# A change to a kernel

A Trainium2 kernel in raw Bass. Each change is traced through the code before it is run; then its result is given, and at the end why.

## The inputs

From the reference program:

~~~python
D_MODEL = 1024
BATCH = 1
SEQ = 256
DEPTH = 1
PLE_DIM = 256
MOBA_HEADS = 8
MOBA_HEAD_DIM = D_MODEL // 16
MOBA_WIDTH = MOBA_HEADS * MOBA_HEAD_DIM
MOBA_BLOCK = 256
MOBA_TOPK = 3
MOBA_Q_CHUNK = 64
RET_HEADS = 4
RET_HEAD_DIM = D_MODEL // 8
RET_WIDTH = RET_HEADS * RET_HEAD_DIM
RET_CHUNK = 256
MIX_WIDTH = MOBA_WIDTH + RET_WIDTH
IN_PROJ_WIDTH = 3 * MOBA_WIDTH + 4 * RET_WIDTH
SEQ_PAD_MULTIPLE = 256
D_FF = 2816
CONV_WIDTH = 3
RMS_EPS = 1e-6
GN_EPS = 1e-5
CHUNK = 64
EPS = 1e-6
ROPE_THETA = 10000.0
A_HEADS = 8
A_DK = 64
A_DV = 64
CONV_K = 4
B_HEADS = 8
B_KV_HEADS = 2
B_HD = 64
IDX_HEADS = 8
IDX_HD = 64
TOPK_MAX = 256
N_GROUPS = 4
EXPERTS_PER_GROUP = 4
N_EXPERTS = N_GROUPS * EXPERTS_PER_GROUP
TOPK_IN_GROUP = 2
D_EXPERT = 256
A_QK_W = A_HEADS * A_DK
A_V_W = A_HEADS * A_DV
B_Q_W = B_HEADS * B_HD
B_KV_W = B_KV_HEADS * B_HD
CONV_W = 2 * A_QK_W + A_V_W
D_IN = sum(n for _, n in IN_SPLITS)
_drawn_inputs = setup_inputs
def setup_inputs(seed=0):
    out = dict(first_inputs(seed))
    for name, value in second_inputs(seed + 1).items():
        if name != "x":
            out[name + "_2"] = value
    return out
def setup_inputs(seed=0):
    import zlib
    import numpy as np
    out = dict(_drawn_inputs(seed))
    spreads = {}
    factors = {'ret_norm': 3.156,
     'conv_b': 2.995,
     'ple_norm': 20.898,
     'b_gate_2': 8.0,
     'a_norm_g_2': 13.444,
     'b_router_group_2': 40.295,
     'b_router_expert_2': 20.314,
     'final_norm_g_2': 8.005,
     'norm2_g_2': 3.646}
    for name, (base, spread) in spreads.items():
        noise = np.random.default_rng([zlib.crc32(name.encode()), seed]).standard_normal(out[name].shape)
        drawn = base * np.exp(spread * noise) if base else spread * noise
        out[name] = jnp.asarray(drawn.astype(out[name].dtype))
    for name, factor in factors.items():
        out[name] = (out[name] * factor).astype(out[name].dtype)
    return out
~~~

## The kernel

This version passes the check below. Parts that the changes do not touch are left out, as marked.

~~~python
from contextlib import ExitStack
import numpy as np
import concourse.bass as bass
from concourse import mybir
from concourse.alu_op_type import AluOpType as ALU
F32 = mybir.dt.float32
F32R = mybir.dt.float32r
I32 = mybir.dt.int32
ACT = mybir.ActivationFunctionType
AX_X = mybir.AxisListType.X
P = 128
S = 256
NT = S // P
D = 1024
KD = D // P
HD = 64
# ... lines 17 to 24 left out
QUARTER = 1024
RING = 6
LEAD = 4
# ... lines 28 to 38 left out
B_PLE_DOWN = B_FFN_LAST + 1
B_PLE_GATE = B_PLE_DOWN + 1
B_AZ = B_PLE_GATE + 2
B_IQ = B_AZ + 1
B_KV = B_IQ + 1
B_BQ = B_KV + 1
B_AQ = B_BQ + 1
B_GATES = B_AQ + 3
B_PROJ = B_GATES + 4
B_WOUT2 = B_PROJ + 2
B_MOE = B_WOUT2 + 2
N_BLOCKS = B_MOE
N_QUARTERS = 4 * N_BLOCKS
N_HALVES = 2 * N_BLOCKS
GROUPS = 4
GROUP_EXPERTS = N_EXPERTS // GROUPS
TILES = 2
SLOTS = TILES * P
EXPERTS = ((0, 0), (1, 0), (1, 1), (1, 2), (1, 3), (0, 1), (3, 0), (2, 0), (2, 1), (3, 1), (0, 2), (3, 2), (2, 2), (2, 3),
           (3, 3), (0, 3))
UNITS = [(s, t) for s, (rank, _) in enumerate(EXPERTS) for t in range(NT if rank == 0 else 1)]
LAST_UNIT = len(UNITS) - 1
STEPS = [(n_, q) for q in range(4) for n_ in range(2)] + [(n_, q) for n_ in range(2) for q in (4, 5)]
for n_ in range(2, len(UNITS)):
    STEPS += [(n_, q) for q in range(4)] + [(n_ - 1, q) for q in (4, 5) if n_ > 2]
STEPS += [(LAST_UNIT, 4), (LAST_UNIT, 5)]
STREAM = list(dict.fromkeys((UNITS[n_][0], q) for n_, q in STEPS))
SLOT_HALVES = len(STREAM) // 2
# ... lines 67 to 72 stand in the diff
    return STEPS.index((n, q))
def streamed(n, q):
    return STREAM.index((UNITS[n][0], q))
def first_use(j):
    return min(i for i, (n, q) in enumerate(STEPS) if streamed(n, q) == j)
def last_use(j):
    return max(i for i, (n, q) in enumerate(STEPS) if streamed(n, q) == j)
RELEASES = sorted(range(len(STREAM)), key=last_use)
def heir_of(j):
    return RELEASES[j - W_RING]
def place_of(j):
    return j if j < W_RING else place_of(heir_of(j))
def split_steps():
    steps = []
    for j in range(len(STREAM)):
        if j < W_RING:
            steps.append(max(first_use(j) - 4, FREE_STEP * (j >= 8), 0))
        else:
            assert heir_of(j) < j
            steps.append(max(steps[-1] + 1, last_use(heir_of(j)) + 2))
        assert j < 4 or steps[-1] + 2 <= first_use(j)
    return steps
SPLIT_AT = split_steps()
def slot_tile(n):
    return {1: 0, 2: 1, 3: 1}.get(EXPERTS[UNITS[n][0]][0])
def turn_step(n):
    if n < 2:
        return step_of(0, 4 + n)
    return step_of(n + 1, 2) if n < LAST_UNIT else step_of(n - 1, 5)
# ... lines 102 to 112 left out
def weight_stream(a):
# ... lines 114 to 116 left out
    for first, width in ((base, ret), (0, moba)):
        for i in range(2):
            qs += feature_block(w1[:, first + i * width:first + (i + 1) * width])
        qs += token_block(w1[:, first + 2 * width:first + 3 * width])
# ... lines 121 to 135 left out
    for name, n in (("a_q", 512), ("a_k", 512), ("a_v", 512), ("a_z", 512), ("small", 16), ("b_q", 512), ("b_k", 128),
                    ("b_v", 128), ("i_q", 512), ("i_k", 64), ("i_w", 8), ("gate_a", D), ("gate_b", D)):
# ... lines 138 to 158 left out
    router = np.concatenate([a["w_router_group_2"][0], a["w_router_expert_2"][0]], axis=1)
    smalls = [w.reshape(KD, P, -1).transpose(1, 0, 2).reshape(P, -1) for w in (small, router)]
# ... lines 161 to 166 left out
def delta_slots():
    first, second = [("decay", 0), ("begin", 0)], [("decay", 1), ("begin", 1)]
    first += [(stage, 0) for stage in STAGES]
# ... lines 170 to 172 left out
    return first + second + [("old", 2), ("new", 2), ("old", 3), ("new", 3)]
# ... lines 174 to 260 left out
def program(nc, weights, smalls, x_in, p_in, vec_in, rows, con_in, slot_in, pos_in, out):
    ctx = ExitStack()
    with ctx:
        made = {}
        def sem(name):
            if name not in made:
                made[name] = ctx.enter_context(nc.semaphore(name))
            return made[name]
# ... lines 269 to 278 left out
        g_hi, g_lo = (g_space[:, 16 + i * KD * S:16 + (i + 1) * KD * S] for i in range(2))
# ... lines 280 to 285 left out
        h_hi, h_lo, g_hi, g_lo = (x[:, :].rearrange("p (k s) -> p k s", s=S) for x in (h_hi, h_lo, g_hi, g_lo))
        p_hi, p_lo = (x[:, :].rearrange("p (k s) -> p k s", s=S) for x in (p_hi, p_lo))
        x_sb = sb("x_sb", NT * D)
        x3 = x_sb[:, :].rearrange("p (t n) -> p t n", t=NT)
        tok_at = nc.sbuf_base
        tok = sb("tok", NT * D)
# ... lines 292 to 306 left out
        bank = [ctx.enter_context(nc.psum_tensor(f"bank{i}", [P, 512], F32)) for i in range(8)]
# ... lines 308 to 320 left out
        (conv, act, ple, _, norm_row) = carve(1536, 2 * 512, 2 * 512, NT * D, NT * 512, D)
# ... lines 322 to 324 left out
        gain_squares = carve(1536, NT * D)[0].rearrange("p (t n) -> p t n", t=NT)
# ... lines 326 to 360 left out
        (_, _, raw_more, _, _, _, slot_silu, slot_act, slot_con, route, slot_route) = carve(
            0, TILES * D, TILES * D, 6 * QUARTER, 4 * QUARTER, NT * SLOTS, TILES * S, S, S, SLOT_CON_N, 360, 200)
        def rounded(name, of, at, cols):
            return nc.alloc_sbuf_tensor_at(name, [P, cols], F32R, offset=of + 4 * at)[:, :]
        slot_lo, slot_hi = (rounded(f"slot_{n}", work_at, i * TILES * D, TILES * D) for i, n in enumerate(("lo", "hi")))
        candidates = work[:, TILES * D:TILES * D + GROUPS * 2 * QUARTER]
        y_hi, y_lo = (x.rearrange("p (t n) -> p t n", t=TILES) for x in (slot_hi, slot_lo))
        slot_hi, slot_lo = (x.rearrange("p (t k c) -> p k t c", t=TILES, c=P) for x in (slot_hi, slot_lo))
        w_at = 2 * TILES * D + 6 * QUARTER
# ... lines 370 to 388 left out
        def slot_ring(j):
            r = place_of(j)
            if r == W_RING - 1:
                return tok_hi
            of, r = ((w_hi, w_lo), r) if r < RING else ((more_hi, more_lo), r - RING)
            if r == 2 and of[0] is more_hi:
                return row_hi, row_lo
            return [x[:, r * QUARTER:(r + 1) * QUARTER] for x in of]
        final_squares = nc.alloc_sbuf_tensor_at("final_squares", [P, NT * D], F32, offset=h_at)[:, :].rearrange(
            "p (t n) -> p t n", t=NT)
        tok_hi = [x[:, 4:8, :].rearrange("p k s -> p (k s)") for x in (g_hi, g_lo)]
        tok_lo = [y_lo[:, t, :] for t in range(NT)]
        def act_part(x, n):
            return x[:, 0:2, n % 2 * P:(n % 2 + 1) * P]
# ... lines 403 to 418 left out
        (norm_row2,) = carve(ARENA - D, D)
# ... lines 420 to 424 left out
        warm = g_lo[:, 0:2, :].rearrange("p f s -> p (f s)")
# ... lines 426 to 434 left out
        by_group, (first, second) = route[:, 0:2 * 64], (routes(128 + 32 * i, NT * 16) for i in range(2))
# ... lines 436 to 452 left out
        def _(sp):
            for t in range(NT):
                sp.dma_start(x3[:, t, :], x_in[t * P:(t + 1) * P, :]).then_inc(sem("x_loaded"), 16)
# ... lines 456 to 464 left out
            for part, name in enumerate(("first_loaded", "half_loaded0")):
                own = slice(part * QUARTER, (part + 1) * QUARTER)
# ... lines 467 to 508 left out
        def _(pool):
            def lo_half(r, i):
                part = slice(r % RING * QUARTER + i * (QUARTER // 2), r % RING * QUARTER + (i + 1) * (QUARTER // 2))
                return nc.gpsimd.tensor_tensor(w_lo[:, part], raw[:, part], w_hi[:, part].bitcast(F32), ALU.subtract)
# ... lines 513 to 527 left out
            for c in range(2):
                for t in range(NT):
                    of = slice(c * 512, (c + 1) * 512)
                    pool.wait_ge(sem("tok_hi_done"), NT * c + t + 1)
                    nc.gpsimd.tensor_tensor(tok_lo[t][:, of], x3[:, t, of], tok_hi[t][:, of].bitcast(F32), ALU.subtract)\
                        .then_inc(sem("tok_lo_done"), 1)
            for c in range(2):
# ... lines 535 to 537 left out
                pool.wait_ge(sem("x_summed"), c + 5)
                nc.gpsimd.tensor_tensor(tok3[:, 0, of], x3[:, 0, of], norm_row2[:, of], ALU.mult).then_inc(sem("first_gained"), 1)
            pool.wait_ge(sem("final_made"), 2)
            pool.wait_ge(sem("first_gained"), 2)
            nc.gpsimd.tensor_scalar(tok3[:, 0, 512:D], tok3[:, 0, 512:D], final_stat[:, 4, 0:1], None, ALU.mult)\
                .then_inc(sem("first_gained"), 1)
        @block.scalar
        def _(act_e):
# ... lines 546 to 553 left out
            def hi_half(q, i):
                act_e.wait_ge(sem("half_loaded0" if q else "first_loaded"), 16)
                part = slice(q * QUARTER + i * (QUARTER // 2), q * QUARTER + (i + 1) * (QUARTER // 2))
                nc.scalar.activation(w_hi[:, part], raw[:, part], ACT.Copy).then_inc(sem("hi_done"), 1)
            def slot_hi_first():
# ... lines 559 to 562 left out
                for i in range(2):
                    nc.scalar.activation(slot_ring(0)[0][:, i * 512:(i + 1) * 512], first_part(i, chosen), ACT.Copy)\
                        .then_inc(sem("slot_hi_done" if i else "slot_first_hi"), 1)
                nc.scalar.activation(slot_ring(1)[0], slot_quarter(1, chosen), ACT.Copy).then_inc(sem("slot_hi_done"), 1)
            def slot_hi_quarter(j):
                hi_, of = slot_ring(j)[0], slot_quarter(j)
# ... lines 569 to 577 left out
            def second_squares():
                nc.scalar.activation(tok3[:, 1, :], x3[:, 1, :], ACT.Square, scale=D ** -0.5, accum_out=stat[:, 1:2])\
# ... lines 580 to 596 left out
            def exp(n):
                p = moba_p[:, n % 2 * 384:(n % 2 + 1) * 384]
                for t, part in ((0, p[:, 0:P]), (1, p[:, P:384])):
                    act_e.wait_ge(sem("negated_ready"), 2 * n + t + 1)
                    i = 2 * (n % HEADS) + t
                    nc.scalar.activation(part, part, ACT.Exp, bias=stat[:, 32 + i:33 + i], scale=-1.0,
# ... lines 603 to 609 left out
            def mix_hi(k, n, gain=None, to=g_hi):
                act_e.wait_ge(sem("mix_turned"), n // 2 + 1)
                src = bank[4 + k // 2][:, (k % 2) * S:(k % 2 + 1) * S]
                nc.scalar.activation(to[:, k, :], src, ACT.Copy, scale=1.0 if gain is None else gain)\
# ... lines 614 to 678 left out
            def act_hi(i, n_up):
                act_e.wait_ge(sem(f"pair_free{1 - i}"), n_up - i + 10 + 2 * i)
                nc.scalar.copy(g_hi[:, 2 * i:2 * i + 2, :], pair_u[i][1][:, :]).then_inc(sem("act_hi_done"), 1)
# ... lines 682 to 708 left out
            act_e.wait_ge(sem("x_summed"), 4)
# ... lines 710 to 719 left out
            def gained_squares(t):
                act_e.wait_ge(sem("gained"), t + 1)
                nc.scalar.activation(gain_squares[:, t, 0:512], ple3[:, t, 0:512], ACT.Square, scale=D ** -0.5,
                                     accum_out=tile_stat[:, t, 2:3]).then_inc(sem("tile_squares"), 1)
            def plain_squares(c, t):
                act_e.wait_ge(sem("gained"), NT * c + t + 1)
                of = slice(c * 512, (c + 1) * 512)
                nc.scalar.activation(tok3[:, t, of], pair(22 + c)[t][:, :], ACT.Square, scale=D ** -0.5,
# ... lines 728 to 735 left out
            first = 4 * B_PLE_GATE + LEAD
            for q in range(2, 4):
                hi(first + q)
# ... lines 739 to 741 left out
            for q in range(4, 6):
                hi(first + q)
# ... lines 744 to 748 left out
            hi(first + 6)
            plain_squares(1, 0)
            ple_tanh(1, 1)
            hi(first + 7)
# ... lines 753 to 755 left out
            hi(first + 8)
            double_root()
            hi(first + 9)
# ... lines 759 to 762 left out
            for q in range(10, 12):
                hi(first + q)
            for t in range(NT):
                act_e.wait_ge(sem("quarter_done"), 4 * B_AZ + 4)
                nc.scalar.activation(tok3[:, t, 512:D], pair(24)[t][:, :], ACT.Tanh, scale=stat[:, 24 + t:25 + t])\
# ... lines 768 to 805 left out
            def delta_stage(n, stage, t, g):
                d, first = delta[t][g], 4 + 2 * g
# ... lines 808 to 811 left out
                if stage == "square":
                    copy(d["square"], bank_part(first, 0, CHUNK))
                elif stage == "fourth":
                    copy(d["near"], bank_part(first, 0, CHUNK))
                elif stage == "eighth":
                    copy(d["square"], bank_part(first, 0, CHUNK))
                elif stage == "far":
                    copy(d["pair"], bank_part(first + 1, 0, P))
                elif stage == "solve":
                    own = slice(HD * g, HD * g + HD)
                    copy(w_t[t][own, :, :], bank_part(first, 0, P)[own, :, :])
# ... lines 823 to 843 left out
            for q in range(4 * B_IQ, 4 * B_WOUT2):
# ... lines 845 to 875 left out
                if tick == 4 * (B_PROJ - B_IQ) + 3:
                    for k in range(4):
                        mix_hi(k, 12 + k, v("a_norm"), to=mix2_hi)
# ... lines 879 to 912 left out
                if tick == HEAD_TICK + HEAD_PAIRS + 2:
                    for k in range(4, 8):
                        mix_hi(k, 4 + k, to=mix2_hi)
# ... lines 916 to 924 left out
            def part_square(t, c, to):
                x = slice(c * 512, (c + 1) * 512)
                nc.scalar.activation(tok3[:, t, x], x3[:, t, x], ACT.Square, scale=D ** -0.5, accum_out=to)\
                    .then_inc(sem("left_squares"), 1)
            def row_hi_part(t, c):
                part = slice(c * 512, (c + 1) * 512)
                nc.scalar.activation(tok_hi[t][:, part], x3[:, t, part], ACT.Copy).then_inc(sem("tok_hi_done"), 1)
# ... lines 932 to 977 left out
            def turned_copy(n):
                act_e.wait_ge(sem("slot_turned"), n + 1)
                nc.scalar.copy(act_part(g_hi, n), bank[n % 2][:, 0:2 * P].rearrange("p (k c) -> p k c", c=P))\
                    .then_inc(sem("slot_act_copied"), 1)
            def y_first(tile):
                for c in range(2):
                    act_e.wait_ge(sem("quarter_done"), N_QUARTERS + step_of(units_of(tile)[-1], 5) + 1)
                    nc.scalar.copy(y_hi[:, tile, c * 512:(c + 1) * 512], bank[2 + c][:, :]).then_inc(sem("y_hi_done"), 1)
            slot_h_first(range(4))
            for p in range(4, len(STEPS) - 1):
                splits = [j for j in range(4, len(STREAM)) if p == SPLIT_AT[j]]
                if p >= OPENED:
                    for j in splits:
                        slot_hi_quarter(j)
                for n in range(len(UNITS)):
                    if p == turn_step(n):
                        turned_copy(n)
                    if p == step_of(n, 3) + 1:
                        unit_silu(n)
                        if n == LAST_UNIT:
                            prepare_root()
                for tile in range(TILES):
                    if p == step_of(units_of(tile)[-1], 5) + 1:
                        y_first(tile)
                if p == 5:
                    slot_h_first(range(4, KD))
                if p < OPENED:
# ... lines 1005 to 1011 stand in the diff
            def final_root(t):
                act_e.wait_ge(sem("final_made"), 2 * t + 1)
                nc.scalar.activation(final_stat[:, 3, t:t + 1], final_stat[:, 2, t:t + 1], ACT.Sqrt).then_inc(sem("last_rooted"), 1)
            final_square(0, 0)
            final_square(0, 1)
            final_square(1, 0)
            final_root(0)
            final_square(1, 1)
            final_root(1)
            act_e.wait_ge(sem("final_made"), 2)
            act_e.wait_ge(sem("first_gained"), 1)
            nc.scalar.activation(tok3[:, 0, 0:512], tok3[:, 0, 0:512], ACT.Copy, scale=final_stat[:, 4, 0:1])\
                .then_inc(sem("half_scaled"), 1)
            act_e.wait_ge(sem("final_made"), 4)
            act_e.wait_ge(sem("last_gained"), 1)
            nc.scalar.activation(tok3[:, 1, 512:D], tok3[:, 1, 512:D], ACT.Copy, scale=final_stat[:, 4, 1:2])\
                .then_inc(sem("half_scaled"), 1)
            act_e.wait_ge(sem("half_scaled"), 2)
            act_e.dma_start(out[P:2 * P, 512:D], tok3[:, 1, 512:D]).then_inc(sem("stored"), 16)
        @block.tensor
        def _(pe):
            mm = nc.tensor.matmul
            def three(dst, w, h, start, stop, weight_stationary, in_two=False):
                passes = ((0, 0), (0, 1), (1, 0)) if weight_stationary else ((0, 0), (1, 0), (0, 1))
                for n, (i, j) in enumerate(passes):
                    a, b = (w[i], h[j]) if weight_stationary else (h[j], w[i])
                    if in_two and n == 1:
                        for t in range(NT):
                            c = slice(t * P, (t + 1) * P)
                            mm(dst[:, c], a, b[:, c], start=False, stop=False, skip_group_check=True)
                    else:
                        ins = mm(dst, a, b, start=start and n == 0, stop=stop and n == 2, skip_group_check=True)
                return ins
# ... lines 1045 to 1054 left out
            def feature_quarter(n, q, dst, h=(h_hi, h_lo), norm=None, middle=None, in_two=False):
# ... lines 1056 to 1061 left out
                for k in range(KD):
# ... lines 1063 to 1068 left out
                    ins = three(dst, [x[:, k, :] for x in w], [x[:, k, :] for x in h], k == 0, k == KD - 1, True,
# ... lines 1070 to 1081 left out
            def token_quarter(q, u, f, h):
                await_quarter(q)
                w = [x.rearrange("p (k c) -> p k c", c=512) for x in quarter(q)]
                for t in range(NT):
                    for j in range(2):
                        k = 2 * f + j
                        ins = three(pair(u)[t][:, :], [x[:, j, :] for x in w],
# ... lines 1089 to 1097 left out
            def token_half(q, u, f, t, rows_ready=lambda k: None):
# ... lines 1099 to 1101 left out
                for j in range(2):
                    k = 2 * f + j
                    rows_ready(k)
                    ins = three(pair(u)[t][:, :], [x[:, j, :] for x in w],
# ... lines 1106 to 1109 left out
            def row_quarter(n, q, banks, h, k, start, stop, bank_free=None):
                await_quarter(n)
                w = quarter(q)
                for t in range(NT):
                    for c in range(2):
                        if bank_free:
                            bank_free(2 * t + c)
                        ins = three(banks[2 * t + c][:, :], [x[:, c * 512:(c + 1) * 512] for x in w],
                                    [x[:, k, t * P:(t + 1) * P] for x in h], start, stop, False)
                ins.then_inc(sem("quarter_done"), 1)
            def turn_half(n, c):
                for k in range(4 * c, 4 * c + 4):
                    for t in range(NT):
                        ins = nc.tensor.transpose(bank[turned_bank(n, k)][:, k % 2 * S + t * P:k % 2 * S + (t + 1) * P],
                                                  x3[:, t, k * P:(k + 1) * P], ident)
                    if k % 2:
                        ins.then_inc(sem("norm_turned"), 1)
            def spread_root(n, to):
                i = ROOT_ROWS.index(n)
                pe.wait_ge(sem("root_widened"), NT * i + NT)
                for t in range(NT):
                    ins = mm(bank[to][:, t * P:(t + 1) * P], root_wide[:, t, :], ident, start=True, stop=True)
                ins.then_inc(sem("root_spread"), 1)
            def half_quarter(n, q, dst, ks, norm, first_of_bank=True):
                w = [x.rearrange("p (k c) -> p k c", c=P) for x in quarter(q)]
                for k in ks:
                    pe.wait_ge(sem("h_lo_done"), KD * norm + k // 2 * 2 + 2)
                    ins = three(dst, [x[:, k, :] for x in w], [x[:, k, :] for x in (h_hi, h_lo)], first_of_bank and k == 0,
# ... lines 1138 to 1200 left out
            def keep_warm(to, count, x=con[:, 0:2 * P]):
                for i in range(count):
                    mm(bank[to][:, 0:x.shape[1]], x[:, 0:P], x, start=True, stop=True, skip_group_check=True)
            pe.wait_ge(sem("warm_ready"), 1)
            keep_warm(3, 11, warm)
# ... lines 1206 to 1209 left out
            keep_warm(3, 6, warm)
# ... lines 1211 to 1266 left out
            for n, (c, f) in enumerate(WOUT_ORDER):
# ... lines 1268 to 1273 left out
                token_quarter(4 * B_WOUT + n, 7 + c, f, (g_hi, g_lo))
# ... lines 1275 to 1296 left out
            def down_block(base, q0, n_up, start, stop, count=4):
                for k in range(count):
                    if k % 2 == 0:
                        pe.wait_ge(sem("act_lo_done"), n_up + k // 2 + 1)
                    row_quarter(base + q0 + k, q0 + k, bank[4:8], (g_hi, g_lo), k, start and k == 0,
# ... lines 1302 to 1316 left out
            for t in range(NT):
                if t == 1:
                    pe.wait_ge(sem("act_lo_done"), n + 1)
                for k in range(2):
                    await_quarter(q + k)
                    for c in range(2):
                        ins = three(bank[2 * t + c][:, :], [x[:, c * 512:(c + 1) * 512] for x in quarter(q + k)],
# ... lines 1324 to 1327 left out
            for c in range(2):
                for k in range(2):
                    await_quarter(q + 2 + k)
                    for t in range(NT):
                        ins = three(bank[4 + 2 * t + c][:, :], [x[:, c * 512:(c + 1) * 512] for x in quarter(q + 2 + k)],
                                    [x[:, k, t * P:(t + 1) * P] for x in (g_hi, g_lo)], False, k == 1, False)
                    if c:
                        ins.then_inc(sem("quarter_done"), 1)
                        if k == 0:
                            pe.wait_ge(sem("x_summed"), NT)
# ... lines 1338 to 1340 left out
            def turn_last(f):
                if f == 1:
                    pe.wait_ge(sem("x_summed"), 2 * NT)
# ... lines 1344 to 1364 left out
            def small_project():
                for k in range(KD):
                    pe.wait_ge(sem("h_lo_done"), KD * 3 + max(k + 1, 2))
                    c = slice(k * 24, (k + 1) * 24)
                    ins = three(bank[4][0:24, 0:S], (sm_hi[:, c], sm_lo[:, c]), [x[:, k, :] for x in (h_hi, h_lo)],
# ... lines 1370 to 1500 left out
            def delta_stage(n, stage, t, g):
                d, first, second = delta[t][g], 4 + 2 * g, 5 + 2 * g
# ... lines 1503 to 1522 left out
                elif stage == "square":
                    each(first, 0, d["near_t"], d["near"])
                    ins = each(second, 0, d["near"], d["near_t"])
                elif stage == "fourth":
                    each(first, 0, fourth_t, d["square"])
                    ins = each(second, 0, d["square"], d["pair"])
                elif stage == "eighth":
                    each(first, 0, fourth_t, d["near"])
# ... lines 1531 to 1533 left out
                elif stage == "far":
                    m_, m_t = (bank_part(first, 0, P)[:, :, i * CHUNK:(i + 1) * CHUNK] for i in range(2))
# ... lines 1536 to 1545 left out
                else:
                    for c in range(2):
# ... lines 1548 to 1551 left out
                        for m in range(4):
                            ins = mm(bank_part(first, 0, P)[at:at + HD, m, rows], d["pair"][rows, m, HD:P],
# ... lines 1554 to 1606 left out
            def beside(block_):
                first = 4 * (block_ - B_IQ)
                return {"beside": lambda f: second_beside(first + f)}
            def with_middle(block_):
                first = 4 * (block_ - B_IQ)
                return beside(block_) | {"middle": lambda f: second_middle(first + f)}
# ... lines 1613 to 1625 left out
            for i in range(2):
                for f in range(4):
# ... lines 1628 to 1639 left out
                    for j in range(2):
                        if j:
                            delta_slot(2 * (q - 4 * B_IQ) + 1, delta_step)
                        for k in range(4):
                            ins = three(pair(u)[f % 2][:, j * S:(j + 1) * S], [x[:, j, k, :] for x in w],
# ... lines 1645 to 1648 left out
                if f == 0:
                    await_pair(39 + c)
                pe.wait_ge(sem("merged_lo_done"), f + 1)
                if n < 6:
                    token_quarter(4 * B_WOUT2 + n, 39 + c, f, (h_hi, h_lo))
            def turn_tile(t, to):
                pe.wait_ge(sem("pair_free0"), 41 + t)
                for i, b in enumerate(to):
                    n = 4 // len(to)
                    for j in range(n):
                        k = 4 + i * n + j
                        ins = nc.tensor.transpose(bank[b][:, j * P:(j + 1) * P], x3[:, t, k * P:(k + 1) * P], ident)
                    ins.then_inc(sem("norm_turned"), 1)
            for f in (2, 3):
                ins = token_half(4 * B_WOUT2 + 4 + f, 40, f, 0)
            ins.then_inc(sem("tile_ready"), 1)
            await_read(39)
            turn_half(4, 0)
            token_half(4 * B_WOUT2 + 6, 40, 2, 1)
            turn_tile(0, (6,))
            token_half(4 * B_WOUT2 + 7, 40, 3, 1)
            def router(ks, tiles, ready):
                for k in ks:
                    pe.wait_ge(sem("h_lo_done"), KD * 4 + ready(k))
                    at = slice(KD * 24 + 20 * k, KD * 24 + 20 * (k + 1))
                    for t in tiles:
                        own, dst = slice(t * P, (t + 1) * P), bank[2][:, 64 * t:64 * t + 40]
                        mm(dst.rearrange("p (i n) -> p i n", i=2), h_hi[:, k, own], sm[:, :, at], start=k == t == 0, stop=False,
# ... lines 1677 to 1687 stand in the diff
                before, ones = slot_column("before"), slot_column("ones")
                for t in range(NT):
                    ins = mm(bank[3][:, 8:12], ones, group_one[:, t, :], start=t == 0, stop=t == 1)
                ins.then_inc(sem("counted"), 1)
                mm(bank[2][:, 0:4], before, group_one[:, 0, :], start=True, stop=True)
# ... lines 1693 to 1699 stand in the diff
                        ins = mm(gathered(k), x[t][:, k * P:(k + 1) * P], one_hot[:, t, :], start=first and k % 2 == t == 0,
                                 stop=last and t == 1, skip_group_check=True)
                    if last and k % 2:
                        ins.then_inc(sem("gathered"), 1)
            def slot_weights():
                pe.wait_ge(sem("ranked_ready"), 1)
                for tile in range(TILES):
                    for t in range(NT):
                        ins = mm(bank[6][:, 17 * tile:17 * (tile + 1)], one_hot[:, t, tile * P:(tile + 1) * P].bitcast(F32),
                                 scaled[:, t, :], start=t == 0, stop=t == 1)
                ins.then_inc(sem("counted"), 1)
            def unit_up(n, q):
                (s, t), j, tile = UNITS[n], streamed(n, q), slot_tile(n)
                if q == 0 and tile is not None:
                    pe.wait_ge(sem("slot_h_lo"), KD)
                if q == 0 and n - 2 in HOT_TURNS:
                    pe.wait_ge(sem("one_hot_stored"), HOT_TURNS.index(n - 2) + 1)
                w = [x.rearrange("p (k c) -> p k c", c=512) for x in slot_ring(j)]
                for i in range(2):
                    k = 2 * q + i
                    if j == i == 0:
                        pe.wait_ge(sem("slot_first_lo"), 1)
                    else:
                        pe.wait_ge(sem("slot_lo_done"), j + 1)
                    if tile is None:
                        rows_ = [x[:, k, t * P:(t + 1) * P] for x in (h_hi, h_lo)]
                    else:
                        rows_ = [x[:, k, tile, :] for x in (slot_hi, slot_lo)]
                    ins = three(bank[n % 2][:, :], [x[:, i, :] for x in w], rows_, k == 0, k == KD - 1, False)
                ins.then_inc(sem("quarter_done"), 1)
            def turn_act(n):
                pe.wait_ge(sem("slot_product"), n + 1)
                to = bank[n % 2]
                if n in HOT_TURNS:
                    tile = HOT_TURNS.index(n)
                    for t in range(NT):
                        nc.tensor.transpose(to[:, S + t * P:S + (t + 1) * P], one_hot[:, t, tile * P:(tile + 1) * P].bitcast(F32),
                                            ident)
                for k in range(2):
                    ins = nc.tensor.transpose(to[:, k * P:(k + 1) * P], slot_act[:, k * P:(k + 1) * P], ident)
                ins.then_inc(sem("slot_turned"), 1)
            def down_banks(n):
                t = UNITS[n][1]
                return (bank[4 + 2 * t], bank[5 + 2 * t]) if slot_tile(n) is None else (bank[2], bank[3])
            def opens(n):
                return n in (0, 1) or any(n == units_of(tile)[0] for tile in range(TILES))
            def closes(n):
                return n >= LAST_UNIT - 1 or any(n == units_of(tile)[-1] for tile in range(TILES))
            def unit_down(n, q):
                j = streamed(n, q)
# ... lines 1750 to 1758 left out
                for c in range(2):
                    ins = three(down_banks(n)[c][:, :], [x[:, c * 512:(c + 1) * 512] for x in slot_ring(j)],
                                [act_part(x, n)[:, q - 4, :] for x in (g_hi, g_lo)], q == 4 and opens(n), q == 5 and closes(n), False)
                ins.then_inc(sem("quarter_done"), 1)
            def scatter(tile):
                pe.wait_ge(sem("one_hot_stored"), tile + 1)
                pe.wait_ge(sem("y_lo_done"), 2 * tile + 2)
                for t in range(NT):
                    for c in range(2):
                        for y in (y_hi, y_lo):
                            mm(bank[4 + 2 * t + c][:, :], one_hot_t[:, tile, t * P:(t + 1) * P], y[:, tile, c * 512:(c + 1) * 512],
                               start=False, stop=False, skip_group_check=True)
            for p, (n, q) in enumerate(STEPS[:-2]):
                if p == GATHER_STEP:
                    pe.wait_ge(sem("one_hot_ready"), NT)
                    pe.wait_ge(sem("tok_hi_done"), 2 * NT)
                    gather(tok_hi, True, False)
                    pe.wait_ge(sem("tok_lo_done"), 2 * NT)
                    gather(tok_lo, False, True)
                for tile in range(TILES):
                    if p == step_of(units_of(tile)[-1] + 1, 4):
                        scatter(tile)
                for m in range(len(UNITS)):
                    if p == turn_step(m):
                        turn_act(m)
                if p == step_of(0, 4):
                    slot_weights()
                if q < 4:
                    unit_up(n, q)
                else:
# ... lines 1789 to 1798 stand in the diff
        def _(dve):
            V = nc.vector
            chain = [0]
            def link(ins):
                chain[0] += 1
                ins.then_inc(sem("vector_link"), 1)
                dve.wait_ge(sem("vector_link"), chain[0])
            def rsqrt(y, root, v_, done=None, count=1):
                link(V.reciprocal(y, root))
                link(V.tensor_tensor(root, y, y, ALU.mult))
                link(V.scalar_tensor_tensor(root, root, -0.5, v_, ALU.mult, ALU.mult))
                ins = V.scalar_tensor_tensor(y, root, 1.5, y, ALU.add, ALU.mult)
                if done:
                    ins.then_inc(sem(done), 1)
                    dve.wait_ge(sem(done), count)
                else:
                    link(ins)
            def rsqrt_in(y, root, v_, last=None, done=None, count=1):
                link(V.reciprocal(y, root))
                link(V.tensor_tensor(v_, v_, y, ALU.mult))
                link(V.scalar_tensor_tensor(v_, v_, -0.5, y, ALU.mult, ALU.mult))
                ins = V.scalar_tensor_tensor(y if last is None else last, v_, 1.5, y, ALU.add, ALU.mult)
                if done:
                    ins.then_inc(sem(done), 1)
                    dve.wait_ge(sem(done), count)
                else:
                    link(ins)
            def norm(n=None, scratch=None):
                v_ = stat[:, 6:8] if scratch is None else scratch
                V.tensor_tensor_reduce(tok3[:, 0, :], x3[:, 0, :], x3[:, 0, :], 1.0 / D, 0.0, ALU.mult, ALU.add,
# ... lines 1829 to 1835 left out
                if n is not None:
                    for t in range(NT):
                        V.tensor_scalar(tok3[:, t, :], x3[:, t, :], stat[:, 4 + t:5 + t], None, ALU.mult)\
# ... lines 1839 to 1869 left out
            def negate(n, mask):
# ... lines 1871 to 1874 left out
                for t, part in ((0, slice(0, P)), (1, slice(P, 384))):
                    i = 2 * (n % HEADS) + t
                    V.tensor_tensor_reduce(p[:, part], bank[4 + n % 2][:, part], mask(t), -HD ** -0.5, 3e38,
# ... lines 1878 to 1893 left out
            def first_lo_half(q, i, his, ks=()):
                norm_lo(0, "attn_norm", ks)
                dve.wait_ge(sem("hi_done"), his)
                part = slice(q * QUARTER + i * (QUARTER // 2), q * QUARTER + (i + 1) * (QUARTER // 2))
                V.tensor_tensor(w_lo[:, part], raw[:, part], w_hi[:, part].bitcast(F32), ALU.subtract)\
                    .then_inc(sem("first_low_half"), 1)
            V.memset(warm.bitcast(F32), 1.0).then_inc(sem("warm_ready"), 1)
# ... lines 1901 to 1925 left out
            def mix_lo(k, n, gain=None, hi=g_hi, lo=g_lo):
# ... lines 1927 to 1987 left out
            for t in range(NT):
                V.scalar_tensor_tensor(tok3[:, t, 512:D], tok3[:, t, 512:D], stat[:, 24 + t:25 + t], rg[:, t, :], ALU.mult, ALU.mult)\
# ... lines 1990 to 1999 left out
            def add_pair(done, u, c):
                for t in range(NT):
                    dve.wait_ge(sem("quarter_done"), done)
                    V.tensor_tensor(x3[:, t, c * 512:(c + 1) * 512], pair(u)[t][:, :], x3[:, t, c * 512:(c + 1) * 512],
# ... lines 2004 to 2015 left out
            def ffn_up(b, i, n_up, f):
# ... lines 2017 to 2038 left out
                V.tensor_tensor(g_lo[:, 2 * i:2 * i + 2, :], pair_u[i][1][:, :].rearrange("p (f s) -> p f s", s=S),
                                g_hi[:, 2 * i:2 * i + 2, :].bitcast(F32), ALU.subtract).then_inc(sem("act_lo_done"), 1)
# ... lines 2041 to 2060 left out
            for c in range(2):
# ... lines 2062 to 2065 left out
                for t in range(NT):
                    part = x3[:, t, c * 512:(c + 1) * 512]
                    V.tensor_tensor(part, bank[4 + 2 * t + c][:, :], part, ALU.add).then_inc(sem("x_summed"), 1)
                norm_lo(2, "ple_norm", range(4 * c, 4 * c + 4))
            dve.wait_ge(sem("x_summed"), 4)
            norm(scratch=bank[6][:, 0:2])
            V.tensor_scalar(stat[:, 26:28], stat[:, 4:6], 0.5, None, ALU.mult).then_inc(sem("roots_halved"), 1)
            def ple_add(c, t):
# ... lines 2074 to 2077 left out
                link(V.scalar_tensor_tensor(gate, gate, 0.5, x3[:, t, of], ALU.mult, ALU.add))
                V.tensor_tensor(ple3[:, t, of], gate, norm_row[:, of], ALU.mult).then_inc(sem("gained"), 1)
            def gained_squares(t):
                x = ple3[:, t, 512:D]
                dve.wait_ge(sem("pair_free1"), 23)
                link(V.tensor_tensor_reduce(bank[2][:, :], x, x, 1.0 / D, 0.0, ALU.mult, ALU.add, tile_stat[:, t, 3:4]))
            def double_sum():
                x, part = tile_stat, bank[2][:, 4:4 + NT]
# ... lines 2086 to 2089 left out
                link(V.scalar_tensor_tensor(part, double_sums[:, :, 1], RMS_EPS, x[:, :, 2], ALU.mult, ALU.add))
                V.tensor_tensor(double_sums[:, :, 0], part, x[:, :, 3], ALU.add).then_inc(sem("tile_summed"), 1)
# ... lines 2092 to 2108 left out
            def first_out(t):
                V.tensor_scalar(x3[:, t, :], ple3[:, t, :], tile_stat[:, t, 11:12], None, ALU.mult).then_inc(sem("first_out"), 1)
# ... lines 2111 to 2117 left out
            for t in range(NT):
                dve.wait_ge(sem("first_out"), NT)
                dve.wait_ge(sem("az_tanh_ready"), t + 1)
                V.scalar_tensor_tensor(az[:, t, :], tok3[:, t, 512:D], 1.0, pair(24)[t][:, :], ALU.add, ALU.mult)\
# ... lines 2122 to 2207 left out
            def choose_keys():
# ... lines 2209 to 2217 left out
                part = chosen[1][:, P:S]
                V.tensor_tensor(part, part, con[:, CON["key_limit"]], ALU.add).then_inc(sem("keys_chosen"), 1)
# ... lines 2220 to 2330 left out
            def old_state(n, c):
# ... lines 2332 to 2340 left out
                if c < 3:
                    for g, own, done, cross in groups:
                        x = four(state[own, 0:S])
                        last = spread(exp_g[own, t, 16 + 4 * (c % 2):20 + 4 * (c % 2)], HD)
                        V.tensor_tensor(x, x, last, ALU.mult).then_inc(done, 1)
# ... lines 2346 to 2461 left out
            def add_tile(t):
                V.tensor_tensor(x3[:, t, 512:D], pair(40)[t][:, :], x3[:, t, 512:D], ALU.add).then_inc(sem("pair_free0"), 1)
# ... lines 2464 to 2471 left out
            x = x3[:, 0, 512:D]
            link(V.tensor_tensor_reduce(tok3[:, 0, 512:D], x, x, 1.0 / D, 0.0, ALU.mult, ALU.add, stat[:, 0:1]))
# ... lines 2474 to 2531 left out
            def slot_low_first(chosen):
                hi_, lo_ = slot_ring(0)
                for i, name in enumerate(("slot_first_hi", "slot_hi_done")):
                    part = slice(i * 512, (i + 1) * 512)
                    dve.wait_ge(sem(name), 1)
                    V.tensor_tensor(lo_[:, part], first_part(i, chosen), hi_[:, part].bitcast(F32), ALU.subtract)\
                        .then_inc(sem("slot_lo_done" if i else "slot_first_lo"), 1)
            def slot_low(j, chosen=None):
                (hi_, lo_), of = slot_ring(j), slot_quarter(j, chosen)
# ... lines 2541 to 2565 left out
            first_best(first, masked, top)
            link(V.scalar_tensor_tensor(masked, first, -10 * BIG, masked, ALU.mult, ALU.add))
# ... lines 2568 to 2579 left out
            link(V.tensor_tensor(near_first, first, spread(near_w, N_EXPERTS), ALU.mult))
# ... lines 2581 to 2613 left out
            def unit_act_low(n):
                dve.wait_ge(sem("slot_act_copied"), n + 1)
                V.tensor_tensor(act_part(g_lo, n), bank[n % 2][:, 0:2 * P].rearrange("p (k c) -> p k c", c=P),
                                act_part(g_hi, n).bitcast(F32), ALU.subtract).then_inc(sem("slot_act_lo"), 1)
                if n in HOT_TURNS:
                    V.tensor_copy(one_hot_t[:, HOT_TURNS.index(n), :], bank[n % 2][:, S:2 * S]).then_inc(sem("one_hot_stored"), 1)
            def y_second(tile):
                for c in range(2):
                    dve.wait_ge(sem("y_hi_done"), 2 * tile + c + 1)
                    V.tensor_tensor(y_lo[:, tile, c * 512:(c + 1) * 512], bank[2 + c][:, :],
                                    y_hi[:, tile, c * 512:(c + 1) * 512].bitcast(F32), ALU.subtract).then_inc(sem("y_lo_done"), 1)
            def store_slot_weights():
                dve.wait_ge(sem("counted"), 3)
                V.tensor_copy(routed("weight"), bank[6][:, 0:17 * TILES]).then_inc(sem("slot_weights_ready"), 1)
            slot_h_second(range(4))
            for p in range(4, len(STEPS) - 1):
                splits = [j for j in range(4, len(STREAM)) if p == SPLIT_AT[j]]
                if p >= OPENED:
                    for j in splits:
                        slot_low(j)
                for n in range(len(UNITS)):
                    if p == turn_step(n):
                        unit_act_low(n)
                    if p == step_of(n, 3) + 1:
                        unit_product(n)
                for tile in range(TILES):
                    if p == step_of(units_of(tile)[-1], 5) + 1:
                        y_second(tile)
                if p == step_of(0, 4):
                    store_slot_weights()
                if p == step_of(0, 5):
                    slot_h_second(range(4, KD))
                if p < OPENED:
# ... lines 2647 to 2655 stand in the diff
                                       ALU.add, ALU.add).then_inc(sem("final_made"), 1)
            def final_rsqrt(t):
                dve.wait_ge(sem("last_rooted"), t + 2)
                rsqrt(final_stat[:, 4, t:t + 1], final_stat[:, 3, t:t + 1], final_stat[:, 2, t:t + 1], "final_made", 2 * t + 2)
            dve.wait_ge(sem("quarter_done"), N_QUARTERS + step_of(LAST_UNIT - 1, 5) + 1)
# ... lines 2661 to 2672 stand in the diff
            V.scalar_tensor_tensor(tok3[:, 1, 0:512], x3[:, 1, 0:512], final_stat[:, 4, 1:2], norm_row2[:, 0:512],
                                   ALU.mult, ALU.mult).then_inc(sem("final_made"), 1)
def kernel(**a):
    from concourse import bacc
    from concourse.bass_utils import run_bass_kernel_spmd
    a = {name: np.asarray(value) for name, value in a.items()}
    weights, smalls = weight_stream(a)
    arrays = {
        "weights": weights,
        "smalls": smalls,
        "x": np.ascontiguousarray(a["x"][0]),
        "p": np.ascontiguousarray(a["p"][0, 0].T.reshape(PLE_CHUNKS, P, S).transpose(1, 0, 2).reshape(P, -1)),
        "vectors": vector_columns(a),
        "constants": shape_constants(),
        "slot_constants": slot_constants(),
        "positions": np.ascontiguousarray(np.broadcast_to(a["positions_2"][0], (P, S))),
        "final_norm": np.ascontiguousarray(a["final_norm"]),
        "final_norm_2": np.ascontiguousarray(a["final_norm_g_2"]),
    }
    nc = bacc.Bacc("TRN2", target_bir_lowering=False, num_devices=1)
    ap = {name: nc.dram_tensor(f"{name}_dram", v.shape, mybir.dt.from_np(v.dtype), kind="ExternalInput").ap()
          for name, v in arrays.items()}
    out = nc.dram_tensor("out_dram", (S, D), F32, kind="ExternalOutput").ap()
    rows = {name: ap[name] for name in ("final_norm", "final_norm_2")}
    program(nc, ap["weights"], ap["smalls"], ap["x"], ap["p"], ap["vectors"], rows, ap["constants"], ap["slot_constants"],
            ap["positions"], out)
    r = run_bass_kernel_spmd(nc, [{f"{name}_dram": v for name, v in arrays.items()}], core_ids=[0])
    return r.results[0]["out_dram"].reshape(1, S, D)
~~~

## The check

Each version is built for the chip and then run in the instruction-level simulator with its race detector on. The run must end, and the outputs must be finite and agree with the reference within bounds. A version can fail by a data race, a semaphore race, a deadlock, NaN or inf, wrong values, a read of memory that it has not written, or a refusal by the build. The simulator fills memory that was never written with NaN and refuses most reads of bytes that still belong to an earlier tile.

## Change 1, to the kernel above

~~~diff
--- before.py
+++ after.py
@@ -67,6 +67,7 @@
 SLOT_RING = 6
 W_RING = 10
 GATHER_STEP = 4
+LAST_PARTS = ((0, 0, 512), (1, 0, 256), (1, 256, 512))
 OPENED = len(STEPS)
 FREE_STEP = 9
 def step_of(n, q):
@@ -1005,7 +1006,7 @@
                     for j in splits:
                         slot_hi_quarter(j)
             def final_square(t, c):
-                act_e.wait_ge(sem("x_summed"), 4 + 2 * t + c + 1)
+                act_e.wait_ge(sem("x_summed"), 4 + 2 * t + c + 1 + (t == c == 1))
                 of = slice(c * 512, (c + 1) * 512)
                 nc.scalar.activation(final_squares[:, t, of], x3[:, t, of], ACT.Square, scale=D ** -0.5,
                                      accum_out=final_stat[:, c, t:t + 1]).then_inc(sem("final_squares"), 1)
@@ -1677,11 +1678,12 @@
                            skip_group_check=True)
                         ins = mm(dst[:, 0:20], h_lo[:, k, own], sm_hi[:, at], start=False, stop=k == KD - 1, skip_group_check=True)
                 return ins
-            router(range(4), range(NT), lambda k: k // 2 * 2 + 2)
+            router(range(2), range(NT), lambda k: k // 2 * 2 + 2)
             turn_tile(1, (7, 0))
+            router(range(2, 4), range(NT), lambda k: k // 2 * 2 + 2)
             router(range(4, KD), (0,), lambda k: 8)
             router(range(4, KD), (1,), lambda k: 8 + (k - 4) // 2 * 2 + 2).then_inc(sem("logits_ready"), 1)
-            keep_warm(1, 3, warm)
+            keep_warm(1, 8, warm)
             def count_tokens():
                 pe.wait_ge(sem("group_ready"), 1)
                 pe.wait_ge(sem("expert_constants"), 32)
@@ -1693,7 +1695,7 @@
                 mm(bank[2][:, 4:8], ones, group_one[:, 0, :], start=True, stop=False)
                 mm(bank[2][:, 4:8], before, group_one[:, 1, :], start=False, stop=True).then_inc(sem("counted"), 1)
             count_tokens()
-            keep_warm(1, 11, warm)
+            keep_warm(1, 7, warm)
             def gather(x, first, last):
                 for k in range(KD):
                     for t in range(NT):
@@ -1789,10 +1791,10 @@
                     unit_down(n, q)
             pe.wait_ge(sem("slot_act_lo"), LAST_UNIT + 1)
             pe.wait_ge(sem("slot_lo_done"), len(STREAM))
-            for c in range(2):
+            for c, first, last in LAST_PARTS:
                 for k in range(2):
-                    ins = three(down_banks(LAST_UNIT)[c][:, :],
-                                [x[:, c * 512:(c + 1) * 512] for x in slot_ring(streamed(LAST_UNIT, 4 + k))],
+                    ins = three(down_banks(LAST_UNIT)[c][:, first:last],
+                                [x[:, c * 512 + first:c * 512 + last] for x in slot_ring(streamed(LAST_UNIT, 4 + k))],
                                 [act_part(x, LAST_UNIT)[:, k, :] for x in (g_hi, g_lo)], False, k == 1, False)
                 ins.then_inc(sem("last_half_done"), 1)
         @block.vector
@@ -2647,9 +2649,9 @@
                     for j in [4] * (p == step_of(0, 3) + 1) + [5] * (p == step_of(0, 4)) + splits:
                         if j not in (4, 5) or p > 6:
                             slot_low(j)
-            def final_add(t, c):
-                part = x3[:, t, c * 512:(c + 1) * 512]
-                V.tensor_tensor(part, bank[4 + 2 * t + c][:, :], part, ALU.add).then_inc(sem("x_summed"), 1)
+            def final_add(t, c, first=0, last=512):
+                part = x3[:, t, c * 512 + first:c * 512 + last]
+                V.tensor_tensor(part, bank[4 + 2 * t + c][:, first:last], part, ALU.add).then_inc(sem("x_summed"), 1)
             def final_sum(t):
                 dve.wait_ge(sem("final_squares"), 3 * t + 2 - t)
                 V.scalar_tensor_tensor(final_stat[:, 2, t:t + 1], final_stat[:, 0, t:t + 1], RMS_EPS, final_stat[:, 1, t:t + 1],
@@ -2661,12 +2663,14 @@
             final_add(0, 0)
             final_add(0, 1)
             dve.wait_ge(sem("last_half_done"), 1)
-            final_add(1, 0)
+            final_add(1, *LAST_PARTS[0])
             final_sum(0)
             dve.wait_ge(sem("last_half_done"), 2)
-            final_add(1, 1)
+            final_add(1, *LAST_PARTS[1])
             final_rsqrt(0)
-            dve.wait_ge(sem("x_summed"), 8)
+            dve.wait_ge(sem("last_half_done"), 3)
+            final_add(1, *LAST_PARTS[2])
+            dve.wait_ge(sem("x_summed"), 9)
             V.tensor_tensor(tok3[:, 1, 512:D], x3[:, 1, 512:D], norm_row2[:, 512:D], ALU.mult).then_inc(sem("last_gained"), 1)
             final_sum(1)
             final_rsqrt(1)
~~~

### Trace

1. The hunks in order.
 - `LAST_PARTS = ((0, 0, 512), (1, 0, 256), (1, 256, 512))`: a new constant of (c, first, last).
 - ACT `final_square`: the `x_summed` target gains 1 for (1,1).
 - PE router: `range(4)` is split in two around `turn_tile(1, (7, 0))`. This touches banks 2, 7, 0 and `norm_turned`.
 - PE `keep_warm(1, 3)` becomes 8 and the later 11 becomes 7: bank 1, reading `warm` in `g_lo`.
 - PE tail: the last unit's down product runs over three column ranges, with `last_half_done` incremented three times.
 - DVE `final_add` gets column bounds.
 - DVE tail: three adds, a wait for `last_half_done` 3, and `x_summed` 9.

2. Count `x_summed`. The earlier phase ends at 4 (`act_e.wait_ge(sem("x_summed"), 4)`). `final_add(0,0)` gives 5, `(0,1)` gives 6, `(1, 0, 0, 512)` gives 7, `(1, 1, 0, 256)` gives 8 and `(1, 1, 256, 512)` gives 9. ACT's targets are 5 for (0,0), 6 for (0,1), 7 for (1,0) and 4+2+1+1+1 = 9 for (1,1). So the square over `x3[:, 1, 512:1024]` starts after both halves are added. The DVE gain product waits for 9 as well. Pool's targets, `c + 5`, are 5 and 6, met by tile 0's adds as before. These counts agree.

3. Could the tail deadlock? DVE runs the two tile 0 adds, then waits for `last_half_done` 1, adds to reach 7 and calls `final_sum(0)`, which needs `final_squares` 2. ACT supplies that from targets 5 and 6. DVE then waits for 2, adds to reach 8, and `final_rsqrt(0)` waits on `last_rooted`. ACT runs `final_square(1,0)` at 7, already reached, then `final_root(0)` at `final_made` 1, all before `final_square(1,1)`. DVE then waits for `last_half_done` 3, and PE increments it without waiting for anybody. `final_made` still goes 1, 2, 3, 4, 5. No cycle appears.

4. Router move. Does `turn_tile(1, (7, 0))` now overwrite something the old wait protected? It first waits `pair_free0` >= 42, which follows `add_tile(1)`, whose operand is `pair(40)[1]`. Tile 0's share was freed at 41. The preceding router pair still waits for `h_lo_done` 32+2. The lost wait is 32+4, which covers the split of k = 2, 3, read from the bank `turned_bank(4, 2)`. That function is in left-out lines, so whether that bank is 7 or 0 cannot be settled. `turn_half(4, 0)` follows `await_read(39)`, while `turn_tile(0, (6,))` starts its own bank at k = 4. Nothing printed puts k = 2, 3 in bank 7 or 0.

5. The router's numerics: bank 2 takes `start=k == t == 0` once, at the first matmul, in both versions. The transposes in between go to banks 7 and 0, so bank 2's written-bits stay as they were. `norm_turned` increments keep their order: two from `turn_half(4,0)`, one for tile 0, two for tile 1. `add_tile(1)` is fed by `token_half(..., 40, 3, 1)`, earlier on PE, so the wait for 42 does not need the postponed router part.

6. `keep_warm`: 8 and 7 matmuls of 512 columns into bank 1, each with start set. `pe.wait_ge(sem("pair_free0"), 41 + t)` with t = 1 stands earlier on PE. The source is `g_lo[:, 0:2, :]`. Its next printed writer is `unit_act_low(0)`, which waits on `slot_act_copied`, fed through `slot_turned` by a PE transpose later in the stream. Bank 1 is later reopened by `unit_up(1, 0)` with start. Only counts change, so this closes.

7. Shapes in the PE tail. The last of `UNITS` is (15, 1), since `EXPERTS[15]` is (0, 3) with rank 0, so `down_banks` gives banks 6 and 7. Trip 1 is bank 6, columns 0:512, weights 0:512. Trip 2 is bank 7, columns 0:256, weights 512:768. Trip 3 is bank 7, columns 256:512, weights 768:1024. Each trip has two k and three passes, all with start False. Accumulation therefore continues over the bits set since `opens(1)`, and `three` passes `skip_group_check=True`. The destination width matches the weights. The sums are complete and legal.

8. Who else is in bank 7 during trip 3? Trip 2 ends with `ins.then_inc(sem("last_half_done"), 1)`, value 2. PE goes straight to trip 3's six matmuls on `bank[7][:, 256:512]`; no wait stands between trips. DVE holds at `dve.wait_ge(sem("last_half_done"), 2)` and then runs `final_add(1, 1, 0, 256)`, which reads `bank[4 + 2 * t + c][:, first:last]` = `bank[7][:, 0:256]` over all 128 partitions. The bytes are disjoint, but bank and quadrants are the same.

9. Is there an order from elsewhere? Value 2 covers only PE's past. PE waits on nothing DVE does after that add, and DVE waits for 3 only after it has issued the read. So the read and trip 3 are unordered. The Trainium skill's page on PSUM states that a TensorE write and a VectorE read of one bank and quadrant collide even on disjoint columns, that the hardware does not arbitrate, and that guards must go by bank rather than address.

10. Could timing always separate them? DVE first does a 512-column add and `final_sum(0)` with a wait on ACT, so it may arrive late in trip 3 or after it. No semaphore makes that so. A detector that looks for ordering reports the pair whatever the timing.

11. The code before split by whole bank: trip c = 0 was bank 6 and c = 1 was bank 7. DVE read bank 6 under value 1 while PE wrote bank 7, and read bank 7 under value 2 once PE had finished. The new third part removes that separation. The other adds are fine: part 0 reads bank 6 while PE writes only bank 7, and part 2 reads after value 3, past every matmul.

12. Weighing: counts, shapes, accumulation and progress hold, and the router move shows no fault in printed lines. The one fault is the unordered DVE read of bank 7 columns 0:256 beside PE writes to columns 256:512. The forecast is a PSUM bank conflict reported as a data race. The remaining doubt is whether the check judges by bank or only by bytes.

Verdict before the run: it fails with a data race (chance of passing: 22 in 100).

### Result

The version failed with a data race.

~~~text
PsumBankConflict: PSUM bank conflict (core 0): DVE READ(bank7) and the earlier PE WRITE(bank7) both use PSUM bank 7, partitions 0-31, and nothing orders them: the earlier instruction is PE instruction #5273 and engine DVE is only synchronized with PE instructions through #5267.
Prior Instruction I-7592 :  PE Matmult out=[dt.float32@bank7_set+256:[[512, 128], [1, 256]]] in=[dt.float32r@w_hi_set+3840:[[6144, 128], [1, 256]], dt.float32r@g_set+2448:[[4112, 128], [1, 128]]] start_tensor_calc=False stop_tensor_calc=True tile_size=(128, 128) tile_position=(0, 0)  update:S[last_half_done]++1
Current Instruction I-9306 : DVE TensorTensor wait:S[last_half_done]>=2 out=[dt.float32@x_sb_set+1536:[[2048, 128], [1, 256]]] in=[dt.float32@bank7_set:[[512, 128], [1, 256]], dt.float32@x_sb_set+1536:[[2048, 128], [1, 256]]] op=AluOpType.add  update:S[x_summed]++1
~~~

## Why change 1 failed

Another version passed the same check. Against the failing version:

~~~diff
--- before.py
+++ after.py
@@ -67,7 +67,6 @@
 SLOT_RING = 6
 W_RING = 10
 GATHER_STEP = 4
-LAST_PARTS = ((0, 0, 512), (1, 0, 256), (1, 256, 512))
 OPENED = len(STEPS)
 FREE_STEP = 9
 def step_of(n, q):
@@ -1791,11 +1790,10 @@
                     unit_down(n, q)
             pe.wait_ge(sem("slot_act_lo"), LAST_UNIT + 1)
             pe.wait_ge(sem("slot_lo_done"), len(STREAM))
-            for c, first, last in LAST_PARTS:
+            for to, first, last in ((bank[6][:, :], 0, 512), (bank[7][:, 0:256], 512, 768), (bank[2][:, 0:256], 768, 1024)):
                 for k in range(2):
-                    ins = three(down_banks(LAST_UNIT)[c][:, first:last],
-                                [x[:, c * 512 + first:c * 512 + last] for x in slot_ring(streamed(LAST_UNIT, 4 + k))],
-                                [act_part(x, LAST_UNIT)[:, k, :] for x in (g_hi, g_lo)], False, k == 1, False)
+                    ins = three(to, [x[:, first:last] for x in slot_ring(streamed(LAST_UNIT, 4 + k))],
+                                [act_part(x, LAST_UNIT)[:, k, :] for x in (g_hi, g_lo)], k == 0 and first == 768, k == 1, False)
                 ins.then_inc(sem("last_half_done"), 1)
         @block.vector
         def _(dve):
@@ -2649,9 +2647,9 @@
                     for j in [4] * (p == step_of(0, 3) + 1) + [5] * (p == step_of(0, 4)) + splits:
                         if j not in (4, 5) or p > 6:
                             slot_low(j)
-            def final_add(t, c, first=0, last=512):
-                part = x3[:, t, c * 512 + first:c * 512 + last]
-                V.tensor_tensor(part, bank[4 + 2 * t + c][:, first:last], part, ALU.add).then_inc(sem("x_summed"), 1)
+            def final_add(t, c):
+                part = x3[:, t, c * 512:(c + 1) * 512]
+                V.tensor_tensor(part, bank[4 + 2 * t + c][:, :], part, ALU.add).then_inc(sem("x_summed"), 1)
             def final_sum(t):
                 dve.wait_ge(sem("final_squares"), 3 * t + 2 - t)
                 V.scalar_tensor_tensor(final_stat[:, 2, t:t + 1], final_stat[:, 0, t:t + 1], RMS_EPS, final_stat[:, 1, t:t + 1],
@@ -2663,16 +2661,18 @@
             final_add(0, 0)
             final_add(0, 1)
             dve.wait_ge(sem("last_half_done"), 1)
-            final_add(1, *LAST_PARTS[0])
+            final_add(1, 0)
             final_sum(0)
             dve.wait_ge(sem("last_half_done"), 2)
-            final_add(1, *LAST_PARTS[1])
+            final_add(1, 1)
+            dve.wait_ge(sem("x_summed"), 8)
+            dve.wait_ge(sem("last_half_done"), 3)
+            end = x3[:, 1, 768:D]
+            V.tensor_tensor(end, bank[2][:, 0:256], end, ALU.add).then_inc(sem("x_summed"), 1)
             final_rsqrt(0)
-            dve.wait_ge(sem("last_half_done"), 3)
-            final_add(1, *LAST_PARTS[2])
             dve.wait_ge(sem("x_summed"), 9)
+            final_sum(1)
             V.tensor_tensor(tok3[:, 1, 512:D], x3[:, 1, 512:D], norm_row2[:, 512:D], ALU.mult).then_inc(sem("last_gained"), 1)
-            final_sum(1)
             final_rsqrt(1)
             V.scalar_tensor_tensor(tok3[:, 1, 0:512], x3[:, 1, 0:512], final_stat[:, 4, 1:2], norm_row2[:, 0:512],
                                    ALU.mult, ALU.mult).then_inc(sem("final_made"), 1)
~~~

The last unit's down product ends in two column ranges of one bank: `LAST_PARTS` gives `(1, 0, 256)` and `(1, 256, 512)`, both in bank 7. The second range's final matmul raises `last_half_done` to 2, and PE goes on without a wait to six matmuls (two k, three passes) on columns 256:512. DVE passes `dve.wait_ge(sem("last_half_done"), 2)` and reads columns 0:256. The message fits: DVE is synchronized through PE #5267, the named write is #5273, six later, at `bank7_set+256` with `stop_tensor_calc=True`. Its rule, like that of the Trainium skill's PSUM page, goes by bank and partitions, not by columns.

The repair sends columns 768:1024 to `bank[2][:, 0:256]`, with start set at `k == 0 and first == 768`. `final_add(1, 1)` then reads all of bank 7 after value 2, when PE has finished with it. The new `end` add takes bank 2 after value 3, and `x_summed` 8 orders the two adds to `x3`. PE no longer writes bank 7 in that window, so the fault is cured, not hidden.

On a chip (not run) the skill says that a TensorE write overlapping a VectorE read in one bank and quadrant, even at disjoint columns, raises `PSUM_COLLISION` and mostly returns wrong data. Whether they overlap depends on timing.

The trace in hindsight. Steps 8 and 9 decided it: bank 7 is read under value 2 while the third range's matmuls write it, and nothing orders the two. Step 11 rightly named whole-bank parts as the earlier protection. Recounted: six matmuls in the third range match 5273 minus 5267; `x_summed` reaches 9; the last unit is (15, 1), hence banks 6 and 7. Step 4 rested on left-out lines for `turned_bank`; the passing version keeps the router split and the `keep_warm` counts, so they do not fail this check. Step 12's doubt is settled: the check judges by bank and partitions. No second fault was named.

To carry over. When a PSUM result is split into column ranges so that VectorE can start early, check that the range being read and the range still being written lie in different banks; a semaphore per range does not separate two ranges of one bank and quadrant.
